# A change to a kernel

A Trainium2 kernel in raw Bass. Each change is traced through the code before it is run; then its result is given, and at the end why.

## The inputs

From the reference program:

~~~python
D_MODEL = 1024
BATCH = 1
SEQ = 512
DEPTH = 1
CHUNK = 64
D_MIX = D_MODEL
LRU_WIDTH = D_MIX // 4
LRU_HEADS = 4
LRU_HEAD_DIM = LRU_WIDTH // LRU_HEADS
CONV_WIDTH = 4
LRU_C = 8.0
FOX_WIDTH = D_MIX // 2
FOX_HEAD_DIM = 64
FOX_HEADS = FOX_WIDTH // FOX_HEAD_DIM
Q_BLOCK = 128
RWKV_WIDTH = D_MIX - LRU_WIDTH - FOX_WIDTH
RWKV_HEAD_DIM = 64
RWKV_HEADS = RWKV_WIDTH // RWKV_HEAD_DIM
DECAY_RANK = 32
AAA_RANK = 32
GATE_RANK = 64
N_GROUPS = 4
EXPERTS_PER_GROUP = 4
N_EXPERTS = N_GROUPS * EXPERTS_PER_GROUP
TOP_K = 2
D_EXPERT = 256
NORM_EPS = 1e-6
GN_EPS = 64e-5
LRU_COLS = 2 * LRU_WIDTH
FOX_COLS = 3 * FOX_WIDTH + FOX_HEADS
RWKV_COLS = 3 * RWKV_WIDTH + DECAY_RANK + AAA_RANK + GATE_RANK
D_IN = LRU_COLS + FOX_COLS + RWKV_COLS
DEPTH_2 = 2
CHUNK_2 = 128
RET_HEADS = 4
RET_QK_DIM = 128
RET_V_DIM = 256
RET_QK_WIDTH = RET_HEADS * RET_QK_DIM
RET_V_WIDTH = RET_HEADS * RET_V_DIM
GMLP_GROUPS = 4
GMLP_WIDTH = D_MODEL
GMLP_GROUP_DIM = GMLP_WIDTH // GMLP_GROUPS
def setup_inputs(seed=0):
    out = dict(first_inputs(seed))
    for name, value in second_inputs(seed + 1).items():
        if name != "x":
            out[name + "_2"] = value
    return out
def setup_inputs(seed=0):
    import zlib
    import numpy as np
    out = dict(_drawn_inputs(seed))
    spreads = {}
    factors = {'lru_ba': 8.0,
     'lru_bx': 8.0,
     'lru_norm_g': 3.165,
     'fox_qnorm_g': 3.039,
     'fox_knorm_g': 4.147,
     'fox_norm_g': 3.015,
     'rwkv_w2': 8.0,
     'rwkv_a0': 3.407,
     'rwkv_kk': 4.609,
     'rwkv_ka': 3.477,
     'rwkv_ln_g': 5.893,
     'rwkv_ln_b': 8.0,
     'norm2_g': 3.059,
     'router_gb': 3.899,
     'router_eb': 5.293,
     'b_ada_2': 3.19,
     'norm1_2': 8.0,
     'norm2_2': 6.185,
     'bs_gmlp_2': 4.513,
     'vnorm_gmlp_2': 28.388,
     'b_pool_2': 51.645,
     'pool_scale_2': 3.768,
     'final_norm_2': 7.975}
    for name, (base, spread) in spreads.items():
        noise = np.random.default_rng([zlib.crc32(name.encode()), seed]).standard_normal(out[name].shape)
        drawn = base * np.exp(spread * noise) if base else spread * noise
        out[name] = __import__('jax').numpy.asarray(drawn.astype(out[name].dtype))
    for name, factor in factors.items():
        out[name] = (out[name] * factor).astype(out[name].dtype)
    return out
~~~

## The kernel

This version passes the check below. Parts that the changes do not touch are left out, as marked.

~~~python
from contextlib import ExitStack, contextmanager
import concourse.bass as bass
import numpy as np
from concourse import mybir
F32 = mybir.dt.float32
F32R = mybir.dt.float32r
I32 = mybir.dt.int32
ALU = mybir.AluOpType
ACT = mybir.ActivationFunctionType
AX = mybir.AxisListType
P = 128
TOK = 512
TB = TOK // P
D = 1024
KT = D // P
SLAB_COLS = 256
SLAB = KT * SLAB_COLS
EPS = 1e-6
GN_EPS = 64e-5
TINY = 1e-36
IN1_PAIRS, OUT1_PAIRS = 6, 2
GROUPS, PER_GROUP = 4, 4
# ... lines 23 to 26 left out
W_COLS = GROUPS * PER_GROUP + 1
# ... lines 28 to 41 left out
CH = 64
NCH = TOK // CH
HEADS = 4
# ... lines 45 to 54 left out
V1, V1_COLS = _places([
# ... lines 56 to 83 left out
    def __call__(self, ins, sem=None, value=None):
# ... lines 85 to 99 left out
def build(nc, t):
    with ExitStack() as whole:
        def sb(name, shape, dt=F32, ctx=whole):
            return ctx.enter_context(nc.sbuf_tensor("sb_" + name, shape, dt))
        def over(name, base, skip, shape, dt=F32):
            return nc.alloc_sbuf_tensor_at("sb_" + name, shape, dt, offset=nc.lookup_mloc(base).addr + 4 * skip)
        def sem(name):
            return whole.enter_context(nc.semaphore(name))
# ... lines 108 to 112 left out
        w_hi = [sb(f"w_hi{j}", [P, SLAB], F32R) for j in range(2)]
        w_lo = [sb(f"w_lo{j}", [P, SLAB], F32R) for j in range(2)]
        T = sb("T", [P, 4, TOK])
        ident = sb("ident", [P, P])
        ones = sb("ones", [P, P])
        vec = sb("vec", [P, 512])
        mod = vec[:, V1_COLS:V1_COLS + ADA_COLS]
        pd = [whole.enter_context(nc.psum_tensor(f"pd{i}", [P, TOK], F32)) for i in range(4)]
        px = [whole.enter_context(nc.psum_tensor(f"px{i}", [P, TOK], F32)) for i in range(4)]
# ... lines 122 to 124 left out
        slab_done = [sem(f"slab_done{j}") for j in range(2)]
# ... lines 126 to 143 left out
        y_val, y_hi_ready, y_ready = sem("y_val"), sem("y_hi_ready"), sem("y_ready")
# ... lines 145 to 147 left out
        def inner(eng, count, first=0):
# ... lines 149 to 155 left out
        def split_next(act, m, j):
            split(act, m + j, 1 - j)
# ... lines 158 to 180 left out
        def slab_starts(pe, m, j):
            pe.wait_ge(w_lo_ready[j], m + 1)
            if not isinstance(m, int) or m > 0:
                pe.wait_ge(slab_out[j], m)
        def slab_rows(pe, m, j, hi, lo, ready=None):
            slab_starts(pe, m, j)
            for k in range(KT):
                if ready is not None:
                    pe.wait_ge(ready[0], ready[1] + k + 1)
                slab_piece(pe, j, k, hi, lo)
        def slab_piece(pe, j, k, hi, lo, at=None):
            for f in range(2):
                cols = slice(k * SLAB_COLS + f * P, k * SLAB_COLS + f * P + P)
# ... lines 194 to 197 left out
            if k == KT - 1:
                last.then_inc(slab_done[j], 1)
# ... lines 200 to 210 left out
        def token_piece(pe, j, b, hi, lo):
            toks = slice(b * P, (b + 1) * P)
            for n in range(KT // 2):
                k, cols = KT // 2 * j + n, slice(n * TOK, (n + 1) * TOK)
# ... lines 215 to 217 left out
            if b == TB - 1:
                last.then_inc(slab_done[j], 1)
            elif j == 1 and b == 1:
                last.then_inc(token_half, 1)
        def norm_squares(act, sq, parts):
            for n in parts:
                act.activation(sq[:, 2 * n:2 * n + 2], xT[:, 2 * n:2 * n + 2], ACT.Square).then_inc(norm_sq, 1)
# ... lines 225 to 228 left out
        def norm_roots(act, u):
            act.wait_ge(norm_sum, u + 1)
            act.activation(T[:, 0, 0:TB], px[0][:, 0:TB], ACT.Sqrt, bias=EPS, scale=1.0 / D).then_inc(norm_root, 1)
        def norm_hi_part(act, u, sq, shift, slab_behind=None, slab_out_raised=None):
            for k in range(KT):
                if k == 4 and slab_behind is not None:
                    act.wait_ge(raw_loaded[0], 16 * slab_behind + 16)
                    act.wait_ge(slab_done[0], slab_behind)
# ... lines 237 to 271 left out
        def slabs_to_x(pe, m, hi, lo, ready, u, sq, added, raised=None):
# ... lines 273 to 275 left out
            for f in range(2):
                for k in range(KT):
                    cols = slice(k * SLAB_COLS + f * P, k * SLAB_COLS + f * P + P)
# ... lines 279 to 286 left out
                last.then_inc(slab_done[1] if f else half_done, 1)
# ... lines 288 to 325 left out
        def raise_scalar(act, tiles, into, gain):
            for k in tiles:
                act.activation(into[:, k], xT[:, k], ACT.Identity, scale=gain(k)).then_inc(ahead_hi, 1)
        def raise_vector(dve, e, tiles, hi, lo, gain):
            for k in tiles:
                dve.wait_ge(ahead_hi, 8 * e + k + 1)
                dve.scalar_tensor_tensor(lo[:, k], xT[:, k], gain(k), hi[:, k].bitcast(F32), ALU.mult,
                                         ALU.subtract).then_inc(ahead_lo, 1)
# ... lines 334 to 343 left out
        def shift_vector(dve, v, shift):
            v(dve.tensor_copy(shift_parts[:, :, 0], shift))
            dve.tensor_tensor(shift_parts[:, :, 1], shift, shift_parts[:, :, 0].bitcast(F32),
                              ALU.subtract).then_inc(shift_ready, 1)
        def shift_keep(dve, e):
            dve.wait_ge(shift_done, e + 1)
            dve.tensor_copy(shift_row[0:2, :], px[1][0:2, 0:SLAB_COLS]).then_inc(shift_kept, 1)
        def ahead_product(dve, v, m, e):
# ... lines 352 to 354 left out
            dve.wait_ge(slab_done[0], m + 1)
# ... lines 356 to 372 left out
        def slabs_to_x_scalar(act, m, sq, u, rotated=False):
# ... lines 374 to 383 left out
            act.copy(by_half(w_hi[1], 0), by_half(raw[1], 0)).then_inc(half_split, 1)
            act.wait_ge(half_out, u - 2)
            act.activation(sq[:, 6], xT[:, 6], ACT.Square).then_inc(half_sq, 1)
            act.preload_act_table(ACT.Sqrt)
            act.wait_ge(slab_out[1], m + 2)
            act.activation(sq[:, 7], xT[:, 7], ACT.Square).then_inc(norm_sq, 1)
            norm_roots(act, u)
            act.copy(by_half(w_hi[1], 1), by_half(raw[1], 1)).then_inc(w_hi_ready[1], 1)
        def slabs_raised_scalar(act, m, sq, u, rotated, raised, gain):
# ... lines 393 to 403 left out
            act.activation(sq[:, 6], xT[:, 6], ACT.Square).then_inc(half_sq, 1)
# ... lines 405 to 407 left out
            act.activation(sq[:, 7], xT[:, 7], ACT.Square).then_inc(norm_sq, 1)
# ... lines 409 to 423 left out
        def norm_vector(dve, v, u, sq, gain, shift=None, m=None):
# ... lines 425 to 428 left out
        def norm_scaled(dve, u, sq, gain, shift=None, v=None, m=None):
# ... lines 430 to 452 left out
        Y = sb("Y", [P, KT, TOK])
        stage = ExitStack()
        M = sb("M", [P, 36, TOK], ctx=stage)
# ... lines 456 to 467 left out
        v_tok = M[:, 32:34].rearrange("p a (b c) -> p (a b) c", b=2)
        k_tok = M[:, 34:36].rearrange("p a (b c) -> p (a b) c", b=2)
        b_tok = M[:, 2:4].rearrange("p a (b c) -> p (a b) c", b=2)
        OT = M[:, 28:30]
        X, XT = (Y[:, n:n + 2].rearrange("p a (t n) -> p (a t) n", t=2) for n in (0, 4))
        S_old, W_sb, U_sb = Y[:, 0, 0:256], Y[:, 0, 256:512], Y[:, 1, 0:256]
        S_bd = (Y[:, 1, 256:512], Y[:, 2, 0:256])
        d_end = small[:, 0:16].rearrange("p (a b) -> p a b", a=2)
        lru_x, lru_g, lb_sum = M[:, 0:2], M[:, 14:16], M[:, 30:32]
        gelu = lru_g
        xc, li, la = Y[:, 6:8], M[:, 18:20], M[:, 16:18]
        lr, lb = W[:, 2:4], W[:, 8:10]
        lh = lr
        lru_sqr = W[:, 4:6]
# ... lines 482 to 488 stand in the diff
        ada_first = [M[:, 12 + 2 * n:14 + 2 * n].rearrange("p a n -> p (a n)") for n in range(ADA_SLOTS)]
        c_row_first = M[:, 18:20].rearrange("p a n -> p (a n)")
        def qz(h):
            return H[:, h]
        def kz(h):
            return xT[:, 4 + h // 2] if h % 2 == 0 else W[:, 12 + h // 2]
        def spare_row(h):
            return slice(64, 65) if h % 2 == 0 else slice(0, 1)
# ... lines 497 to 526 left out
        ln_mean, ln_cen, ln_sq, ln_var, ln_root, y_rwkv = (stage_sem(n) for n in (
# ... lines 528 to 537 left out
        fox_sq, fox_root, fox_scaled, fox_turned, y_fox, fl_in = (stage_sem(n) for n in (
            "fox_sq", "fox_root", "fox_scaled", "fox_turned", "y_fox", "fl_in"))
        qk_norm, sc_inv, o_out, o_late = (stage_sem(n) for n in ("qk_norm", "sc_inv", "o_out", "o_late"))
        def out_there(eng, n):
            if n < LATE:
                eng.wait_ge(o_out, n + 1)
            else:
                eng.wait_ge(o_late, n - LATE + 1)
# ... lines 546 to 551 left out
        qz_ones = stage_sem("qz_ones")
        LAST_LEVEL = TB * (INVERSE_LEVELS - 1)
        UNITS = [(h, qb) for qb in (3, 2, 1, 0) for h in range(8)]
        BESIDE = 4
        LATE = 16
        QK_AT = (4, 8, 12, 16)
        turn_bank, sum_bank, out_bank = (px[1], pd[3]), (px[2], px[3]), (px[3], pd[2])
        gate_bank = (px[1], px[3], pd[2], pd[3])
        seq_wu, seq_so = px[0], px[2]
        mixers = ExitStack()
        block = mixers.enter_context(nc.Block())
        @block.sync
        def _(sp):
            for n in range(4):
                sp.dma_start(xT[:, 2 * n:2 * n + 2], t["x"][:, 2 * n:2 * n + 2]).then_inc(x_loaded[n], 16)
            sp.dma_start(ones[:], t["ones"]).then_inc(vec_loaded, 16)
            sp.dma_start(ident[:], t["ident"]).then_inc(vec_loaded, 16)
            sp.dma_start(vec[:, 0:V1_COLS], t["vec1"]).then_inc(vec_loaded, 16)
# ... lines 570 to 603 left out
        def _(pool):
# ... lines 605 to 609 left out
            pool.wait_ge(slab_done[1], IN1_PAIRS)
# ... lines 611 to 619 left out
        def _(pe):
            pe.wait_ge(vec_loaded, 48)
            pe.wait_ge(squares_added, 4)
            token_sums(pe, M[:, 0], True, True).then_inc(norm_sum, 1)
# ... lines 624 to 844 left out
            pe.wait_ge(slab_out[0], IN1_PAIRS)
# ... lines 846 to 854 left out
            def seq_means():
                pe.wait_ge(seq_s_out, NCH + 1)
                pe.wait_ge(seq_o_out, NCH)
                for j in range(2):
                    pe.matmul((seq_wu, seq_so)[j][:], blk[:], OT[:, j], start=True, stop=True).then_inc(ln_mean, 1)
# ... lines 860 to 890 left out
            def scores(n):
# ... lines 892 to 896 left out
                if n == 0:
                    pe.wait_ge(slab_out[1], IN1_PAIRS)
# ... lines 899 to 905 left out
                pe.matmul(out[:, keys - P:keys], ident[:], maskneg, start=False, stop=True).then_inc(sc_done, 1)
# ... lines 907 to 926 left out
            def turn_block(i, bank):
                pe.wait_ge(fox_scaled, i + 1)
                for k in range(4):
                    last = pe.transpose(bank[:, k * P:(k + 1) * P], o_tok[i][:, k * P:(k + 1) * P], ident[:])
                last.then_inc(fox_turned, 1)
            for n in range(len(UNITS) + 3):
# ... lines 933 to 956 left out
                if n in (21, 24):
                    spread_ln((21, 24).index(n))
                if n in (26, 28):
                    i = (n - 26) // 2
                    pe.wait_ge(y_rwkv, i + 1)
                    turn_block(i, (seq_wu, seq_so)[i])
# ... lines 963 to 970 stand in the diff
            act.preload_act_table(ACT.Sqrt)
            for n in range(4):
                act.wait_ge(x_loaded[n], 16)
                norm_squares(act, M[:, 0:8], [n])
            split(act, 0, 0)
            norm_scalar(act, 0, M[:, 0:8], first=4)
# ... lines 977 to 979 left out
            def store(m, j, dst):
                act.wait_ge(slab_done[j], m + 1)
                for f in range(2):
                    last = act.copy(dst[:, f], pd[2 * j + f][:])
# ... lines 984 to 986 left out
            act.wait_ge(slab_done[0], 1)
            act.copy(A[:, 6], pd[0][:])
            act.wait_ge(fl_in, 1)
            act.activation(fl[0:8], pd[1][0:8], ACT.Identity,
                           bias=v1("fox_fb", rows=slice(0, 8))).then_inc(slab_out[0], 1)
# ... lines 992 to 994 left out
            act.copy(T[32:64, 3], A[32:64, 6]).then_inc(lora_in, 1)
            act.activation(T[64:128, 3], A[64:128, 6], ACT.Sigmoid).then_inc(lora_gate_in, 1)
            act.wait_ge(lora_w, 1)
            for j in range(2):
                act.activation(B_dec[:, j], px[j][:], ACT.Sigmoid, bias=v1("w0", j)).then_inc(dec_out, 1)
            act.wait_ge(lora_a, 1)
            for j in range(2):
                act.activation(B_a[:, j], px[2 + j][:], ACT.Sigmoid, bias=v1("a0", j)).then_inc(gate_a, 1)
# ... lines 1003 to 1005 left out
            for j in range(2):
                act.copy(g_out[:, j], px[j][:]).then_inc(gate_g, 1)
            for j in range(2):
                act.wait_ge(kk_raw, j + 1)
                act.activation(T[:, j], kk[:, j], ACT.Square).then_inc(kk_sq, 1)
            for j in range(2):
# ... lines 1012 to 1016 left out
                act.activation(QR[:, j, 0], b_s[:, j], ACT.Exp, scale=LOG_DECAY).then_inc(decays, 1)
            store(1, 0, A[:, 0:2])
            split(act, 2, 0)
            for j in range(2):
                act.wait_ge(kk_max, j + 1)
                act.activation(T[:, j], T[:, j], ACT.Ln).then_inc(kk_log, 1)
            for j in range(2):
                act.wait_ge(kk_log, j + 1)
                act.activation(T[:, j], T[:, j], ACT.Exp, scale=-0.5).then_inc(kk_root, 1)
# ... lines 1026 to 1039 left out
            def store_tokens(m, j):
                act.wait_ge(*((slab_done[1], m + 1) if j else (token_half, 1)))
# ... lines 1042 to 1044 left out
            def store_late(m, j, dst):
                act.wait_ge(slab_done[j], m + 1)
# ... lines 1047 to 1049 left out
            def store_gelu(m, j, dst):
                act.wait_ge(slab_done[j], m + 1)
# ... lines 1052 to 1062 left out
            def squares(p):
                if p >= 2:
                    act.wait_ge(qk_sum, p - 1)
                if p >= 4:
                    act.wait_ge(slab_out[p // 2 - 2], IN1_PAIRS - 1)
                act.activation(qk_square[:, p % 2], qk_tile(p), ACT.Square).then_inc(qk_sq, 1)
            def root_log(p):
# ... lines 1070 to 1072 left out
                act.activation(qk_rstd[:, p % 2], sum_bank[p % 2][:], ACT.Ln, bias=EPS,
                               scale=1.0 / 64).then_inc(qk_log, 1)
            def inverse_root(p):
                act.wait_ge(qk_log, p + 1)
                act.activation(qk_rstd[:, p % 2], qk_rstd[:, p % 2], ACT.Exp, scale=-0.5).then_inc(qk_scale, 1)
            for n in range(TB * INVERSE_LEVELS):
# ... lines 1079 to 1081 left out
                act.copy(YS[:, n % 2, 0:HEADS * CH], pd[n % 2][:, 0:HEADS * CH]).then_inc(ct_x_out, 1)
# ... lines 1083 to 1088 left out
                if n == 1:
# ... lines 1090 to 1095 left out
                    for j in range(2):
                        a(act.activation(soft[:, j:j + 1], small[:, 20 + j:21 + j], ACT.Identity,
                                         bias=small[:, 22 + j:23 + j]))
# ... lines 1099 to 1116 left out
            def gate(n):
                dst, bias = ((lr, "lru_ba"), (li, "lru_bx"))[n // 2]
                act.wait_ge(lru_gates, n + 1)
                act.activation(dst[:, n % 2], gate_bank[n][:], ACT.Sigmoid, bias=v1(bias, n % 2)).then_inc(lru_acts, 1)
            def heads(n):
# ... lines 1122 to 1124 left out
                act.copy(kz(2 * n + 1), k_att[:, n]).then_inc(qk_ready, 1)
            def lb_log(j):
                act.wait_ge(lru_b, j + 1)
                act.activation(lb_sum[:, j], lb[:, j], ACT.Ln, bias=1.0)
                act.activation(lb[:, j], lb[:, j], ACT.Ln, bias=TINY, scale=2.0).then_inc(lru_log, 1)
            def lb_root(j):
                act.wait_ge(lru_sqrt_in, j + 1)
                act.activation(lb[:, j], lb[:, j], ACT.Exp, scale=0.5).then_inc(lru_b, 1)
            def decay(j):
                act.wait_ge(lru_acts, 2)
                act.activation(la[:, j], lr[:, j], ACT.Exp, scale=small[:, 18 + j:19 + j])
                act.activation(lb[:, j], lr[:, j], ACT.Tanh, scale=small[:, 16 + j:17 + j]).then_inc(lru_b, 1)
# ... lines 1137 to 1148 left out
            def copy_turned(n):
                keys = (UNITS[n][1] + 1) * P
                act.wait_ge(sc_tr, n + 1)
                if n >= 4:
                    act.wait_ge(sc_pv, n - 3)
                act.copy(probsT[:, n % 4, 0:keys], turn_bank[n % 2][:, 0:keys]).then_inc(sc_tr_out, 1)
            def weighted_out(n):
                h, i = UNITS[n][0], n // 8
                if n < LATE:
                    act.wait_ge(sc_pv, n + 1)
# ... lines 1159 to 1165 stand in the diff
            def block_logs(i, count):
                act.wait_ge(fox_sq, i + count)
                act.activation(small[:, 48 + i:48 + i + count], small[:, 44 + i:44 + i + count], ACT.Ln, bias=EPS,
                               scale=1.0 / 512).then_inc(fox_log, 1)
            def block_inverses(i, count, logs):
                act.wait_ge(fox_log, logs)
                act.activation(small[:, 52 + i:52 + i + count], small[:, 48 + i:48 + i + count], ACT.Exp,
                               scale=-0.5).then_inc(fox_root, 1)
            for n in range(len(UNITS) + 4):
                if n < len(UNITS):
                    keys = (UNITS[n][1] + 1) * P
# ... lines 1177 to 1180 left out
                    act.activation(probs[:, n % 4, 0:keys], pd[n % 2][:, 0:keys], ACT.Exp,
                                   bias=small[:, 32 + n % 4:33 + n % 4],
                                   accum_out=small[:, 36 + n % 4:37 + n % 4]).then_inc(sc_exp, 1)
# ... lines 1184 to 1189 left out
                if n in (8, 9):
                    act.wait_ge(ln_cen, n - 7)
                    act.activation(ln_v[:, n - 8], ln_c[:, n - 8], ACT.Square).then_inc(ln_sq, 1)
# ... lines 1193 to 1202 left out
                if n in (12, 14):
                    j = (n - 12) // 2
                    act.wait_ge(lru_val, j + 1)
                    act.activation(lru_sqr[:, j], lh[:, j], ACT.Square).then_inc(lru_sq, 1)
                if n == 18:
                    act.wait_ge(sums_out, 1)
                    act.activation(small[:, 64:68], small[:, 64:68], ACT.Ln, bias=EPS, scale=1.0 / 256)
                    act.activation(small[:, 68:84], small[:, 68:84], ACT.Ln, bias=GN_EPS,
                                   scale=1.0 / CH).then_inc(sums_log, 1)
                if n == 19:
                    act.wait_ge(sums_log, 1)
                    act.activation(small[:, 64:84], small[:, 64:84], ACT.Exp, scale=-0.5).then_inc(ln_root, 1)
                if n == 20:
                    block_logs(0, 2)
                if n == 21:
                    block_inverses(0, 2, 1)
                if n == 24:
                    act.wait_ge(y_lru, 2)
                    split_next(act, IN1_PAIRS - 1, 1)
                if n == 28:
# ... lines 1223 to 1230 stand in the diff
            def ada_begin(n):
                    dve.wait_ge(ada_first_loaded[n % ADA_SLOTS], 16 * (n // ADA_SLOTS) + 16)
                    tile = ada_first[n % ADA_SLOTS]
                    dve.tensor_tensor_reduce(tile, tile, c_row_first, 1.0, 0.0, ALU.mult, ALU.add,
                                             mod[:, n:n + 1]).then_inc(ada_used, 1)
            sq = M[:, 0:8]
# ... lines 1237 to 1302 left out
            tiles = lambda ap: ap.rearrange("p (a b) -> p a b", a=HEADS)
# ... lines 1304 to 1332 left out
            def normalise(p):
                dve.wait_ge(qk_scale, p + 1)
                to, gain = (k_att[:, p], v1("fox_kn")) if p < 4 else (q_raw[:, p - 4], small[:, 30:31])
# ... lines 1336 to 1402 left out
            def chunk_s_out(c):
                dve.wait_ge(seq_s, c + 1)
                for j in range(2):
                    for u in range(2):
                        head, cols = slice(64 * u, 64 * u + 64), slice(j * P + 64 * u, j * P + 64 * u + 64)
# ... lines 1408 to 1412 left out
            dve.wait_ge(slab_out[0], IN1_PAIRS)
# ... lines 1414 to 1432 left out
            def ln_centre(j):
                dve.wait_ge(ln_mean, j + 1)
                v(dve.scalar_tensor_tensor(ln_c[:, j], (seq_wu, seq_so)[j][:], -1.0 / CH, OT[:, j], ALU.mult, ALU.add),
                  ln_cen, j + 1)
            def rwkv_out(j):
                dve.wait_ge(ln_spread, j + 1)
                v(dve.tensor_tensor(ln_p[:, j], ln_p[:, j], (seq_wu, seq_so)[j][:], ALU.mult))
                v(dve.tensor_tensor(Y[:, 6 + j], ln_p[:, j], bonus[:, j], ALU.add), y_rwkv, j + 1)
            def ln_scaled(j):
# ... lines 1442 to 1448 stand in the diff
                b = UNITS[8 * i][1]
                gain = vec[:, V1["fox_norm"]].unsqueeze(2).to_broadcast([P, 4, P])
                v(dve.tensor_tensor(Y[:, 2:6, b * P:(b + 1) * P], bank[:].rearrange("p (k n) -> p k n", k=4), gain,
                                    ALU.mult), y_fox, i + 1)
            def weighted_out(n):
                h, i = UNITS[n][0], n // 8
                dve.wait_ge(sc_pv, n + 1)
                dve.tensor_scalar(o_tok[i][:, h * CH:(h + 1) * CH], out_bank[n % 2][:, 0:CH],
                                  small[:, 40 + n % 4:41 + n % 4], None, ALU.mult).then_inc(o_late, 1)
            for n in range(len(UNITS) + 4):
                c = BESIDE + n
                if n < len(UNITS):
                    keys = (UNITS[n][1] + 1) * P
# ... lines 1462 to 1500 left out
                if n == 22:
                    dve.wait_ge(lru_spread, 1)
                    for j in range(2):
                        v(dve.scalar_tensor_tensor(Y[:, j], lh[:, j], v1("lru_norm", j), seq_so[:], ALU.mult,
                                                   ALU.mult), y_lru, j + 1)
                if n in (23, 26):
                    rwkv_out((23, 26).index(n))
                if n in (24, 25):
                    scale_block(n - 24)
                if n in (28, 30):
                    i = (n - 28) // 2
                    block_out(i, (seq_wu, seq_so)[i])
                if n == 31:
# ... lines 1514 to 1528 stand in the diff
        lay = sb("lay", [P, V2_COLS + ADA_COLS + 16])
        small2 = sb("small2", [P, 72])
        next_mod = sb("next_mod", [P, 16])
        shift_parts = sb("shift_parts", [P, KT, 2], F32R)
        shift_out = sb("shift_out", [P, 2])
        shift_row = sb("shift_row", [P, SLAB_COLS])
        V_tok = V[:].rearrange("p (b a) n -> p b (a n)", b=TB)
# ... lines 1536 to 1540 left out
        moe_raw = [raw[0][:], raw[1][:]] + [over(f"moe_raw{2 + n}", (y_hi, y_lo)[n // 2], (n % 2) * SLAB, [P, SLAB])[:]
# ... lines 1542 to 1553 left out
        hidT_hi = [over(f"hidT_hi{n}", T, TOK + 256 * n, [P, 256], F32R)[:] for n in range(2)]
        hidT_lo = [over(f"hidT_lo{n}", T, 2 * TOK + 256 * n, [P, 256], F32R)[:] for n in range(2)]
        x_hi, x_lo = (over(name, base, 0, [P, KT, TOK], F32R) for name, base in (("x_hi", V), ("x_lo", QK)))
# ... lines 1557 to 1561 left out
        ada_mid = [flat(tile) for tile in (QK[:, 0:2], QK[:, 2:4], O[:, 6:8], MG[:, 6:8])]
        c_row_mid = flat(O[:, 4:6])
        ada_late = [flat(V[:, 2 * n:2 * n + 2]) for n in range(ADA_RING)]
        c_row_late = flat(QK[:, 6:8])
        mod_part = small2[:, 8:8 + ADA_RING]
        cos, sin, decT, decq = MG[:, 0], MG[:, 1], MG[:, 2], MG[:, 3]
# ... lines 1568 to 1573 stand in the diff
        group_ready, group_sum, ranked_all, counted, pos_ready, place_ready = (sem(n) for n in (
            "group_ready", "group_sum", "ranked_all", "counted", "pos_ready", "place_ready"))
        table_ready, pos_turned, gathered, gath_out, comb_ready, weight_mm, weight_ready = (sem(n) for n in (
            "table_ready", "pos_turned", "gathered", "gath_out", "comb_ready", "weight_mm", "weight_ready"))
        moe_loaded = [sem(f"moe_loaded{n}") for n in range(MOE_RAW)]
        moe_hi, moe_lo, moe_used, moe_silu, moe_hid, moe_turned, moe_hT_hi, moe_hT_lo = (
# ... lines 1580 to 1604 left out
        def y_scalar(act, m, j, func, n, yb, vb):
            act.wait_ge(slab_done[j], m + 1)
            act.wait_ge(y_ready, yb + 2 * n - 2)
# ... lines 1608 to 1612 left out
            for f in range(2):
                act.wait_ge(y_val, vb + 2 * n + f + 1)
                act.copy(y_hi[:, bass.ds(2 * n + f, 1)], T[:, tj + f:tj + f + 1]).then_inc(y_hi_ready, 1)
# ... lines 1616 to 1620 left out
        def y_raised(act, vb):
            for f in range(2):
                act.wait_ge(y_val, vb + f + 1)
                act.copy(y_hi[:, f], T[:, f]).then_inc(y_hi_ready, 1)
        def y_vector(dve, v, m, j, value, n, yb, vb, tj=None, wait=None):
# ... lines 1626 to 1628 left out
                dve.wait_ge(*wait)
            tj = 2 * j if tj is None else tj
            for f in range(2):
                value(T[:, tj + f:tj + f + 1], f).then_inc(y_val, 1)
            for f in range(2):
                dve.wait_ge(y_hi_ready, yb + 2 * n + f + 1)
# ... lines 1635 to 1640 stand in the diff
        def round_vector(dve, src, yb):
            for k in range(KT):
                dve.wait_ge(y_hi_ready, yb + k + 1)
                dve.tensor_tensor(y_lo[:, k], src[:, k], y_hi[:, k].bitcast(F32), ALU.subtract).then_inc(y_ready, 1)
            dve.wait_ge(y_ready, yb + KT)
        def add_to_x(dve, v, m, j, tile, gate=None, half=None, between=None):
            if half is None:
                dve.wait_ge(slab_done[j], m + 1)
            for f in range(2):
                if half is not None:
                    dve.wait_ge(*((slab_done[j], m + 1) if f else (half_done, half)))
                to = xT[:, bass.ds(tile + 2 * j + f, 1)]
                bank = pd[2 * j + f][:].unsqueeze(1)
# ... lines 1654 to 1667 left out
        def _(sp):
# ... lines 1669 to 1678 left out
            sp.wait_ge(y_ready, KT)
# ... lines 1680 to 1682 left out
            for q in range(MOE_SLABS):
# ... lines 1684 to 1693 left out
                else:
                    for j in range(2):
                        sp.wait_ge(slab_done[j], LAYERS_AT)
# ... lines 1697 to 1702 left out
            def layer_loads(l, first):
# ... lines 1704 to 1714 left out
                sp.wait_ge(y_ready, Y_LAYERS + Y_PER_LAYER * l + Y_G + KT)
# ... lines 1716 to 1776 left out
        def _(pe):
            router_w = vec[:, V1["router_w"]].rearrange("p (k n) -> p k n", k=KT)
            blocks = [slice(b * P, (b + 1) * P) for b in range(TB)]
# ... lines 1780 to 1786 left out
            def turn_g(k):
                if k >= 2:
                    pe.wait_ge(h_ready, KT + k - 1)
                for b in range(TB):
                    last = pe.transpose(px[2 + k % 2][:, blocks[b]], MG[:, k, blocks[b]], ident[:])
                last.then_inc(ht_done, 1)
            def token_squares(pair, first):
                for f in range(2):
                    for b in range(TB):
                        last = pe.matmul(px[0][:, b:b + 1], pair[:, f, blocks[b]], ones[:, 0:1],
                                         start=(first and f + b == 0), stop=(not first and f == 1),
                                         skip_group_check=True)
                return last
# ... lines 1800 to 1806 stand in the diff
                    slab_piece(pe, j, k, y_hi, y_lo)
                for k in (2 * n - 2, 2 * n - 1):
                    logit_piece(k)
                for k in (2 * n - 2, 2 * n - 1):
                    turn_g(k)
                for k in range(5, KT):
                    slab_piece(pe, j, k, y_hi, y_lo)
# ... lines 1814 to 1870 left out
            def gate_up(x, part):
# ... lines 1872 to 1882 left out
                for n in range(4):
                    k = 4 * part + n
                    cols = slice(n * TOK, (n + 1) * TOK)
# ... lines 1886 to 1900 left out
            def down(x):
# ... lines 1902 to 1908 left out
                for kt in range(2):
                    hi, lo = hidT_hi[x % 2][:, kt * P:(kt + 1) * P], hidT_lo[x % 2][:, kt * P:(kt + 1) * P]
                    for n in range(2):
                        cols = slice(kt * D + n * TOK, kt * D + (n + 1) * TOK)
# ... lines 1913 to 1959 left out
            for l in range(LAYERS):
# ... lines 1961 to 1965 left out
                def branch(at, y_at):
                    with inner(pe, 4) as i:
                        slab_rows(pe, L + at + i, 0, h_hi, h_lo)
                        pe.wait_ge(y_ready, yb + y_at + KT)
# ... lines 1970 to 2041 left out
                def pool_slab(n):
# ... lines 2043 to 2046 left out
                    for gi in range(2):
                        for et in range(2):
                            out = (pd if gi == 0 else px)[2 * j + et][:]
                            for kt in range(2):
                                cols = slice((2 * gi + kt) * SLAB_COLS + et * P,
                                             (2 * gi + kt) * SLAB_COLS + et * P + P)
                                k = 2 * (2 * n + gi) + kt
                                pe.wait_ge(y_ready, yb + Y_PIN + k + 1)
# ... lines 2055 to 2057 left out
                    last.then_inc(slab_done[j], 1)
# ... lines 2059 to 2066 left out
                pe.wait_ge(y_ready, yb + Y_POUT + KT)
# ... lines 2068 to 2070 left out
                def up_down(q, last_group=False):
# ... lines 2072 to 2076 left out
                    else:
                        for n in range(4):
                            slab_rows(pe, at + n // 2, n % 2, h_hi, h_lo)
                    down_ready = (y_ready, yb + Y_FF + 8 * q)
                    if last_group:
                        slabs_to_x(pe, at + 2, y_hi, y_lo, down_ready, 4 + 2 * l, O, 4 * l + 6,
# ... lines 2083 to 2085 left out
                    else:
                        for n in range(4):
                            slab_rows(pe, at + 2 + n // 2, n % 2, y_hi, y_lo, down_ready if n == 0 else None)
                up_down(0)
                with inner(pe, FF_GROUPS - 1, 1) as q:
                    up_down(q)
                up_down(FF_GROUPS - 1, True)
# ... lines 2093 to 2099 stand in the diff
                    act.wait_ge(norm_added, 1)
                act.activation(sq_pairs[n], xT[:, 2 * n:2 * n + 2], ACT.Square).then_inc(norm_sq, 1)
            def keep_turned(k):
# ... lines 2103 to 2109 stand in the diff
                    square_pair(n - 1)
                    keep_turned(2 * n - 2)
                    keep_turned(2 * n - 1)
            square_pair(3)
            act.preload_act_table(ACT.Sqrt)
            keep_turned(6)
            keep_turned(7)
            act.wait_ge(norm_sum, 2)
            act.activation(token_rstd, px[0][:, 0:TB], ACT.Sqrt, bias=EPS, scale=1.0 / D).then_inc(norm_root, 1)
            def moe_split(q):
# ... lines 2120 to 2122 left out
                elif q < 2:
                    act.wait_ge(slab_done[q], LAYERS_AT)
                act.copy(moe_w_hi[q % MOE_W], moe_raw[q % MOE_RAW]).then_inc(moe_hi, 1)
# ... lines 2126 to 2128 left out
            for n in range(2 * KT):
                act.wait_ge(gathered, n + 1)
                act.copy((h_hi, h_lo)[n % 2][:, n // 2], pd[n % 4][:]).then_inc(gath_out, 1)
                if n == 3:
                    act.wait_ge(r_exp_in, 1)
                    act.activation(rt[:, 0:80], rt[:, 0:80], ACT.Exp).then_inc(r_exp, 1)
# ... lines 2135 to 2138 left out
            for x in range(EXPERT_STEPS + 1):
                if x:
# ... lines 2141 to 2143 left out
                    act.copy(hidT_hi[(x - 1) % 2], px[(x - 1) % 2][:, 0:256]).then_inc(moe_hT_hi, 1)
# ... lines 2145 to 2150 left out
                if x == EXPERT_STEPS - 1:
                    act.wait_ge(moe_acc, STAIRS - 1)
                    act.wait_ge(blk_lo, STAIRS - 1)
                    for b in range(TB - 1):
                        act.copy(acc_hi[:, b * D:(b + 1) * D], acc[:, b * D:(b + 1) * D]).then_inc(y_blk_hi, 1)
# ... lines 2156 to 2163 left out
                scale = weight[:, W_COLS - 1:W_COLS] if x < PER_GROUP else weight[:, bass.ds(s_at, 1)]
                act.activation(gated[x % 2], pd[x % 2][:, 0:256], ACT.Silu, scale=scale).then_inc(moe_silu, 1)
# ... lines 2166 to 2170 left out
                if x % PER_GROUP in (1, 2) and i < STAIRS:
# ... lines 2172 to 2177 left out
                    act.copy(sorted_blk[i % 2][:, half], src).then_inc((blk_hi, blk_lo)[half], 1)
            act.wait_ge(moe_acc, STAIRS)
            act.copy(acc_hi[:, 3 * D:4 * D], acc[:, 3 * D:4 * D]).then_inc(y_blk_hi, 1)
# ... lines 2181 to 2189 left out
            for l in range(LAYERS):
# ... lines 2191 to 2195 left out
                act.dma_start(MG[:, 2:4], t["decays"]).then_inc(tables_loaded, 16)
# ... lines 2197 to 2202 left out
                def angle_tables():
# ... lines 2204 to 2207 left out
                    act.activation(cos, turns, ACT.Sin, bias=0.5 * float(np.pi), scale=-1.0).then_inc(tables_ready, 1)
                def plain(m, j, k, func=ACT.Copy, scale=1.0, split_yet=True):
                    if split_yet:
                        split_next(act, m, j)
                    act.wait_ge(slab_done[j], m + 1)
# ... lines 2213 to 2215 left out
                def by_tokens(at, func, pairs_before, behind_first=None, behind_copies=None):
                    for n in range(2):
# ... lines 2218 to 2222 left out
                        for j in range(2):
                            act.wait_ge(*((slab_done[1], m + 1) if j else (token_half, pairs_before + n + 1)))
# ... lines 2225 to 2229 left out
                def round_value(k, yo, vo):
                    act.wait_ge(y_val, vb + vo + k + 1)
                    act.copy(y_hi[:, k], O[:, k]).then_inc(y_hi_ready, 1)
                def branch_gate(m):
                    split_next(act, m, 0)
                    act.wait_ge(slab_done[0], m + 1)
# ... lines 2236 to 2249 left out
                def head_norm(h):
                    act.wait_ge(ret_sum, 4 * l + h + 1)
                    act.activation(T[:, 2], px[2][:], ACT.Sqrt, bias=EPS, scale=1.0 / 256).then_inc(ret_root, 1)
# ... lines 2253 to 2255 left out
                for h in range(HEADS):
# ... lines 2257 to 2262 left out
                    for et in range(2):
                        act.copy(O[:, 2 * h + et], px[et][:]).then_inc(ret_stored, 1)
                    for et in range(2):
                        act.wait_ge(ret_stored, 8 * l + 2 * h + et + 1)
                        act.activation(T[:, et], O[:, 2 * h + et], ACT.Square).then_inc(ret_sq, 1)
                    act.wait_ge(slab_done[j], m + 1)
# ... lines 2269 to 2273 left out
                    act.copy(sum_hi[:], T[:, 0]).then_inc(ret_sum_hi, 1)
# ... lines 2275 to 2285 left out
                act.wait_ge(y_ready, yb + Y_G + KT)
# ... lines 2287 to 2290 left out
                act.activation(small2[:, 16:20], small2[:, 12:16], ACT.Sqrt, bias=EPS,
                               scale=1.0 / D).then_inc(vs_root, 1)
                with inner(act, 3) as i:
                    branch_gate(L + L_BR0 + 1 + i)
                for n in range(4):
# ... lines 2296 to 2299 left out
                    act.wait_ge(slab_done[j], m + 1)
# ... lines 2301 to 2316 left out
                def late_gate(i):
                    j, at = (0, m + i) if i < 3 else (1, m + 2)
                    act.wait_ge(slab_done[j], at + 1)
                    if i < 2:
                        split_front(act, m + i + 1, 4 * l + i + 2)
                        act.wait_ge(y_ready, yb + Y_PIN + 2 * i + 2)
# ... lines 2323 to 2327 left out
                def pool_out(n):
                    act.wait_ge(slab_done[1], m + n + 1)
                    if n:
                        act.wait_ge(y_ready, yb + Y_POUT + 4)
# ... lines 2332 to 2336 left out
                    for k in range(4):
                        act.wait_ge(y_val, vb + VAL_POUT + 4 * n + k + 1)
                        act.copy(y_hi[:, 4 * n + k], T[:, k]).then_inc(y_hi_ready, 1)
                def round_merged(i):
                    act.wait_ge(branch_part, 8 * l + 4 + i + 1)
                    for k in (2 * i, 2 * i + 1):
                        act.copy(h_hi[:, k], MG[:, k]).then_inc(y_hi_ready, 1)
# ... lines 2344 to 2380 left out
                up_down(FF_GROUPS - 1, True)
            u = 2 + 2 * LAYERS
            for a0, a1 in ((0, 2), (2, 4), (4, 6), (6, 7), (7, 8)):
                act.wait_ge(norm_val, 8 * u + a1)
                act.dma_start(t["out"][:, a0:a1], O[:, a0:a1]).then_inc(out_stored, 16)
            act.wait_ge(out_stored, 80)
# ... lines 2387 to 2393 stand in the diff
                                  ht_hi[:, :, k * P:(k + 1) * P].bitcast(F32), ALU.subtract).then_inc(h_ready, 1)
            for n in range(4):
                dve.wait_ge(x_loaded[n], 32)
                add_to_x(dve, v, IN1_PAIRS + n // 2, n % 2, 4 * (n // 2))
                for k in (2 * n, 2 * n + 1):
                    dve.tensor_scalar(MG[:, k], xT[:, k], v1("norm2", k), None, ALU.mult).then_inc(norm_val, 1)
# ... lines 2400 to 2459 left out
            def moe_rest(q):
                dve.wait_ge(moe_hi, q + 1)
                dve.tensor_tensor(moe_w_lo[q % MOE_W], moe_raw[q % MOE_RAW], moe_w_hi[q % MOE_W].bitcast(F32),
                                  ALU.subtract).then_inc(moe_lo, 1)
# ... lines 2464 to 2505 left out
            for x in range(EXPERT_STEPS + 1):
                if x:
                    dve.wait_ge(moe_hT_hi, x)
                    dve.tensor_tensor(hidT_lo[(x - 1) % 2], px[(x - 1) % 2][:, 0:256],
                                      hidT_hi[(x - 1) % 2].bitcast(F32), ALU.subtract).then_inc(moe_hT_lo, 1)
# ... lines 2511 to 2519 left out
                if x == EXPERT_STEPS - 1:
                    for b in range(TB - 1):
                        dve.wait_ge(y_blk_hi, b + 1)
                        dve.tensor_tensor(acc_lo[:, b * D:(b + 1) * D], acc[:, b * D:(b + 1) * D],
                                          acc_hi[:, b * D:(b + 1) * D].bitcast(F32), ALU.subtract).then_inc(y_blk_lo, 1)
# ... lines 2525 to 2541 left out
            dve.tensor_tensor(acc_lo[:, 3 * D:4 * D], acc[:, 3 * D:4 * D], acc_hi[:, 3 * D:4 * D].bitcast(F32),
                              ALU.subtract).then_inc(y_blk_lo, 1)
# ... lines 2544 to 2567 left out
            for l in range(LAYERS):
# ... lines 2569 to 2602 left out
                def remainders(tiles, y_at, lo=y_lo, hi=y_hi, src=O):
                    for k in tiles:
                        dve.wait_ge(y_hi_ready, y_at + k + 1)
                        dve.tensor_tensor(lo[:, k], src[:, k], hi[:, k].bitcast(F32),
                                          ALU.subtract).then_inc(y_ready, 1)
                    dve.wait_ge(y_ready, y_at + k + 1)
# ... lines 2609 to 2611 left out
                def squares_rest(h):
                    dve.wait_ge(ret_sum_hi, 4 * l + h + 1)
                    dve.tensor_tensor(sum_lo[:], T[:, 0], sum_hi[:].bitcast(F32), ALU.subtract).then_inc(ret_sum_lo, 1)
# ... lines 2615 to 2642 left out
                def branch_product(at, i, part=None):
                    m = L + at + i
                    dve.wait_ge(slab_out[0], m + 1)
                    dve.wait_ge(slab_done[1], m + 1)
# ... lines 2647 to 2685 left out
                for k in range(KT):
# ... lines 2687 to 2689 left out
                    bias = b_sgu[:, (k // 2) * P:(k // 2 + 1) * P].unsqueeze(1).to_broadcast([P, TB, P])
# ... lines 2691 to 2697 left out
                for g, w in enumerate(WIN):
# ... lines 2699 to 2705 left out
                    count = vec[:, V1["inv_count"]][:, 16 * g:16 * g + 16].unsqueeze(1).to_broadcast([P, 2, 16])
# ... lines 2707 to 2782 left out
    before, upto, eye = (a.astype(np.float32) for a in (cs < cq, cs <= cq, cs == cq))
# ... lines 2784 to 2813 left out
def lay_out(inputs):
# ... lines 2815 to 2831 left out
    for l in range(LAYERS):
        w = a["w_in_2"][l]
        cols = {n: (token_slabs if n in ("v", "vs") else slabs_of)(w[:, s:e]) for n, s, e in (
# ... lines 2835 to 2912 left out
~~~

## The check

Each version is built for the chip and then run in the instruction-level simulator with its race detector on. The run must end, and the outputs must be finite and agree with the reference within bounds. A version can fail by a data race, a semaphore race, a deadlock, NaN or inf, wrong values, a read of memory that it has not written, or a refusal by the build. The simulator fills memory that was never written with NaN and refuses most reads of bytes that still belong to an earlier tile.

## Change 1, to the kernel above

~~~diff
--- before.py
+++ after.py
@@ -482,7 +482,10 @@
         ln_c, ln_v, ln_p = M[:, 32:34], M[:, 34:36], M[:, 10:12]
         q_raw = T[:, 0:4]
         v_att, k_att = xT[:, 0:4], xT[:, 4:8]
-        o_tok, o_sq = [M[:, n] for n in (0, 1, 8, 9)], T[:, 2]
+        y_hi, y_lo, o_last = (over(name, M, n * TOK, [P, count, TOK], dt) for name, n, count, dt in (
+            ("y_hi", 16, KT, F32R), ("y_lo", 24, KT, F32R), ("o_last", 9, 1, F32)))
+        o_last = o_last[:, 0]
+        o_tok, o_sq = [M[:, n] for n in (0, 1, 8)] + [o_last], T[:, 2]
         qk_square, qk_rstd = Y[:, 2:4], Y[:, 6:8]
         fl_a, fl_b = M[0:8, 0], M[0:8, 1]
         probs, probsT = H[:, 12:16], M[:, 4:8]
@@ -963,8 +966,6 @@
                 if n == 32:
                     pe.wait_ge(y_fox, 1)
                     turn_block(2, seq_wu)
-            pe.wait_ge(y_fox, 2)
-            turn_block(3, seq_so)
         @block.scalar
         def _(act):
             a = steps["scalar"] = Steps(act, scalar_steps)
@@ -1159,7 +1160,7 @@
                     act.wait_ge(sc_inv, n + 1)
                     act.activation(o_tok[i][:, h * CH:(h + 1) * CH], out_bank[n % 2][:, 0:CH], ACT.Copy,
                                    scale=small[:, 40 + n % 4:41 + n % 4]).then_inc(o_out, 1)
-                if h == 7:
+                if h == 7 and i < TB - 1:
                     out_there(act, n)
                     act.activation(o_sq, o_tok[i], ACT.Square,
                                    accum_out=small[:, 44 + i:45 + i]).then_inc(fox_sq, 1)
@@ -1223,8 +1224,11 @@
                     block_logs(2, 1)
                 if n == 29:
                     block_inverses(2, 1, 2)
-            block_logs(3, 1)
-            block_inverses(3, 1, 3)
+                if n in (26, 27, 30, 31):
+                    k = {26: 0, 27: 1, 30: 6, 31: 7}[n]
+                    if k >= 6:
+                        act.wait_ge(y_rwkv, k - 5)
+                    act.copy(y_hi[:, k], Y[:, k]).then_inc(y_hi_ready, 1)
         @block.vector
         def _(dve):
             v = steps["vector"] = Steps(dve, vector_steps)
@@ -1442,7 +1446,7 @@
                 dve.scalar_tensor_tensor(ln_p[:, j], ln_c[:, j], v1("ln_g", j), g_out[:, j], ALU.mult, ALU.mult)
                 v(dve.scalar_tensor_tensor(bonus[:, j], bonus[:, j], v1("ln_b", j), g_out[:, j], ALU.add, ALU.mult))
             def scale_block(i):
-                dve.wait_ge(fox_root, (1, 1, 2, 3)[i])
+                dve.wait_ge(fox_root, (1, 1, 2)[i])
                 v(dve.tensor_scalar(o_tok[i], o_tok[i], small[:, 52 + i:53 + i], None, ALU.mult), fox_scaled, i + 1)
             def block_out(i, bank):
                 dve.wait_ge(fox_turned, i + 1)
@@ -1514,15 +1518,18 @@
                     scale_block(2)
                 if n == 34:
                     block_out(2, seq_wu)
-            scale_block(3)
-            block_out(3, seq_so)
+                if n in (29, 32):
+                    k = (29, 32).index(n)
+                    dve.wait_ge(y_hi_ready, k + 1)
+                    dve.tensor_tensor(y_lo[:, k], Y[:, k], y_hi[:, k].bitcast(F32),
+                                      ALU.subtract).then_inc(y_ready, 1)
+            dve.wait_ge(o_late, len(UNITS) - LATE)
         mixers.close()
         stage.close()
         nc.clear_and_free_semaphores(stage_sems)
         nc.all_engine_barrier()
-        y_hi = sb("y_hi", [P, KT, TOK], F32R)
-        y_lo = sb("y_lo", [P, KT, TOK], F32R)
-        V, QK, MG = (sb(n, [P, KT, TOK]) for n in ("V", "QK", "MG"))
+        V, QK, y_home, MG = (sb(n, [P, tiles, TOK]) for n, tiles in (("V", KT), ("QK", KT), ("y_home", 2 * KT), ("MG", KT)))
+        assert nc.lookup_mloc(y_home).addr == nc.lookup_mloc(y_hi).addr
         O = Y
         v2 = sb("v2", [P, LAYERS, V2_COLS])
         b_ada = sb("b_ada", [P, LAYERS * ADA_COLS])
@@ -1568,6 +1575,9 @@
         pos, ang, turns = MG[:, 4], MG[:, 5], MG[:, 6]
         SCT, KD, QD, ST, ST3 = MG[:, 4], MG[:, 5], MG[:, 6], MG[:, 7], T[:, 3]
         w_sgu, tri, b_sgu = QK[:, 5], QK[:, 6, 0:P], QK[:, 7]
+        last_sq, last_root, last_scaled, last_turned, last_out = (sem(n) for n in (
+            "last_sq", "last_root", "last_scaled", "last_turned", "last_out"))
+        last_logged = sem("last_logged")
         stage2_loaded = sem("stage2_loaded")
         route_loaded = sem("route_loaded")
         ht_done, logits, r_exp_in, r_exp = (sem(n) for n in ("ht_done", "logits", "r_exp_in", "r_exp"))
@@ -1635,6 +1645,13 @@
                 dve.tensor_tensor(y_lo[:, bass.ds(2 * n + f, 1)], T[:, tj + f:tj + f + 1],
                                   y_hi[:, bass.ds(2 * n + f, 1)].bitcast(F32), ALU.subtract).then_inc(y_ready, 1)
             dve.wait_ge(y_ready, yb + 2 * n + 2)
+        Y_ORDER = (0, 1, 6, 7, 2, 3, 4, 5)
+        last_sum, last_log, last_inv = (T[:, 0, n:n + 1] for n in range(3))
+        LAST_TOKENS = UNITS[-1][1]
+        def round_rest(dve, n):
+            dve.wait_ge(y_hi_ready, n + 1)
+            dve.tensor_tensor(y_lo[:, Y_ORDER[n]], Y[:, Y_ORDER[n]], y_hi[:, Y_ORDER[n]].bitcast(F32),
+                              ALU.subtract).then_inc(y_ready, 1)
         def round_scalar(act, src, yb):
             for k in range(KT):
                 act.copy(y_hi[:, k], src[:, k]).then_inc(y_hi_ready, 1)
@@ -1800,7 +1817,20 @@
             for n in range(4):
                 m, j = IN1_PAIRS + n // 2, n % 2
                 if n == 0:
-                    slab_rows(pe, m, j, y_hi, y_lo, (y_ready, 0))
+                    slab_starts(pe, m, 0)
+                    for i, k in enumerate(Y_ORDER):
+                        if i == 2:
+                            pe.wait_ge(last_scaled, 1)
+                            for f in range(4):
+                                last = pe.transpose(px[0][:, blocks[f]], o_last[:, blocks[f]], ident[:])
+                            last.then_inc(last_turned, 1)
+                        pe.wait_ge(y_ready, i + 1)
+                        for f in range(2):
+                            cols = slice(k * SLAB_COLS + f * P, k * SLAB_COLS + f * P + P)
+                            pe.matmul(pd[f][:], w_hi[0][:, cols], y_hi[:, k], start=(i == 0), stop=False)
+                            pe.matmul(pd[f][:], w_hi[0][:, cols], y_lo[:, k], start=False, stop=False)
+                            last = pe.matmul(pd[f][:], w_lo[0][:, cols], y_hi[:, k], start=False, stop=(i == KT - 1))
+                    last.then_inc(slab_done[0], 1)
                     continue
                 slab_starts(pe, m, j)
                 for k in range(5):
@@ -2093,7 +2123,15 @@
         @block.scalar
         def _(act):
             a = steps["scalar"].again(act)
-            round_scalar(act, Y, 0)
+            act.activation(T[:, 2], o_last, ACT.Square, accum_out=last_sum).then_inc(last_sq, 1)
+            act.wait_ge(last_sq, 1)
+            act.activation(last_log, last_sum, ACT.Ln, bias=EPS, scale=1.0 / 512).then_inc(last_logged, 1)
+            act.wait_ge(last_logged, 1)
+            act.activation(last_inv, last_log, ACT.Exp, scale=-0.5).then_inc(last_root, 1)
+            split_next(act, IN1_PAIRS, 0)
+            act.wait_ge(last_out, 1)
+            for n in range(4, KT):
+                act.copy(y_hi[:, Y_ORDER[n]], Y[:, Y_ORDER[n]]).then_inc(y_hi_ready, 1)
             def square_pair(n):
                 act.wait_ge(slab_out[n % 2], IN1_PAIRS + n // 2 + 1)
                 if n == 3:
@@ -2103,7 +2141,7 @@
                 act.wait_ge(ht_done, k + 1)
                 act.copy(ht_hi[:, :, k * P:(k + 1) * P], px[2 + k % 2][:].rearrange(
                     "p (b n) -> p b n", b=TB)).then_inc(norm_hi, 1)
-            for n in range(4):
+            for n in range(1, 4):
                 if n < 3:
                     split_next(act, IN1_PAIRS + n // 2, n % 2)
                 if n:
@@ -2387,7 +2425,17 @@
         @block.vector
         def _(dve):
             v = steps["vector"].again(dve)
-            round_vector(dve, Y, 0)
+            round_rest(dve, 2)
+            round_rest(dve, 3)
+            dve.wait_ge(last_root, 1)
+            dve.tensor_scalar(o_last, o_last, last_inv, None, ALU.mult).then_inc(last_scaled, 1)
+            dve.wait_ge(last_turned, 1)
+            gain = vec[:, V1["fox_norm"]].unsqueeze(2).to_broadcast([P, 4, P])
+            dve.tensor_tensor(Y[:, 2:6, LAST_TOKENS * P:(LAST_TOKENS + 1) * P],
+                              px[0][:].rearrange("p (k n) -> p k n", k=4), gain, ALU.mult).then_inc(last_out, 1)
+            for n in range(4, KT):
+                round_rest(dve, n)
+            dve.wait_ge(y_ready, KT)
             def turned_rest(k):
                 dve.wait_ge(norm_hi, KT + k + 1)
                 dve.tensor_tensor(ht_lo[:, :, k * P:(k + 1) * P], px[2 + k % 2][:].rearrange("p (b n) -> p b n", b=TB),
~~~

### Trace

1. Hunks in order.
- `y_hi` (M tiles 16-23), `y_lo` (24-31) and `o_last` (tile 9) become overlays on `M`; `o_tok[3]` is renamed to `o_last`.
- PE loses the `y_fox` 2 wait and `turn_block(3, seq_so)`.
- Scalar loses the square, log and inverse of block 3. It gains four `y_hi` copies (k 0, 1, 6, 7) at n 26, 27, 30, 31.
- Vector loses `scale_block(3)` and `block_out(3)`. It gains `y_lo` 0, 1 at n 29, 32 and a wait on `o_late`.
- `V`, `QK`, `y_home`, `MG` are allocated after `stage.close()`, with an address assert.
- Six semaphores and `Y_ORDER` are new.
- PE unrolls slab n = 0 in `Y_ORDER`, with four transposes into `px[0]`.
- Scalar and Vector finish block 3 and the remaining splits in the second block.

2. Addresses. Does `y_home` start at `y_hi`? `M` is 36 tiles above `Y`. After it is freed, `V` takes M tiles 0-7, `QK` 8-15, `y_home` 16-31, `MG` 32-39. The overlay is at `4 * skip` = 4*16*512 = 32768 bytes, which is 16 tiles of 2048 bytes, so the assert holds. `y_lo` is at tile 24, inside the 16 tiles of `y_home`. The total stays 40 tiles, the same as before, and `MG` keeps its address. `o_last` is tile 9, which is `QK[:, 1]`.

3. Who fills `o_last`? `o_tok[3]` is the same AP, shape [P, 512]. Units 24-31 are above `LATE` = 16, so Vector's `weighted_out` writes them in 64-column pieces, each with `.then_inc(o_late, 1)`. That gives 32-16 = 16 increments, and the new wait asks for `len(UNITS) - LATE` = 16. The barrier then puts Scalar's square after all of them. Every byte is written under that name.

4. Counts left behind. Scalar squares only i = 0..2, so `fox_sq` reaches 3 and `block_logs(2, 1)` waits for 3. `block_inverses(2, 1, 2)` waits `fox_log` 2: one increment from `block_logs(0, 2)`, one from `block_logs(2, 1)`. `fox_root` ends at 2, and `scale_block(2)` reads entry 2 of the tuple, which is 2. `turn_block(2)` waits `fox_scaled` 3. Nobody is left waiting for a removed increment. The last stage increments, `o_late` among them, are met by waits before the semaphores are cleared.

5. Early `y_hi` copies. Are `Y[:, 0]`, `Y[:, 1]` ready at n = 26, 27? Vector writes them at n = 22 with `y_lru` 1 and 2, and Scalar passed `act.wait_ge(y_lru, 2)` at n = 24. For k = 6 the wait is `y_rwkv` 1, for k = 7 it is 2, raised by Vector at n = 23 and 26. The reads are closed.

6. What do those writes overwrite? Tiles 16, 17 held `la`, which feeds the scan behind `lh`. `Y[:, 0:2]` is made from `lh`, so `y_lru` 2 covers it. `li` at 18, 19, `OT` at 28, 29 and `lb_sum` at 30, 31 are not touched in this block. The printed names `ln_p` (10, 11), `probsT` (4-7) and `ln_c`, `ln_v` (32-35) lie elsewhere. Tiles 22, 23 (written after `y_rwkv`) and 24, 25 (written at n 29, 32) belong to names in lines left out. That stays open, though the waits at k = 6, 7 sit behind the last printed readers of `bonus` and `ln_p` for that j.

7. Can the first block lock? Vector at n = 29 waits `y_hi_ready` 1 from Scalar's n = 26, and at n = 32 waits 2 from n = 27. Scalar at 30 and 31 waits on Vector's 23 and 26. All waits point to earlier trips, so no cycle.

8. Semaphore totals. `y_hi_ready`: 4 in block one (order 0, 1, 6, 7), 4 in block two, total 8. `y_ready`: 2, then `round_rest(2)`, `round_rest(3)`, then four more, total 8. Both equal what the old rounding gave, so base values such as `Y_LAYERS` hold. One engine increments each, and the Trainium skill describes the Scalar and Vector queues as strict FIFO. `round_rest(2)` waits 3 and treats k = 6, the third copy. PE at i waits `y_ready` i+1 and reads `Y_ORDER[i]`, matching piece by piece.

9. Second-block chain. Scalar squares `o_last` into `T[:, 2]` with `accum_out=last_sum`, waits `last_sq`, takes Ln, waits `last_logged`, takes Exp into `last_inv`. The waits are needed since the skill's VectorE page reports a stale ScalarE accumulator operand without a semaphore. Vector waits `last_root`, scales in place, raises `last_scaled`. PE transposes, raises `last_turned`. Vector writes `Y[:, 2:6, 0:128]` (the last unit has qb = 0) and raises `last_out`. Scalar copies k = 2..5, Vector subtracts, PE continues at i = 4. Bias and scale equal those of the removed block.

10. Does PE block the chain? At i = 0, 1 `y_ready` is already 2. At i = 2 it waits `last_scaled`, which needs Vector's two rests (`y_hi_ready` 3, 4, already raised) and Scalar's root. Neither needs PE. `split_next(act, IN1_PAIRS, 0)` now precedes the `last_out` wait. Could slab data for `raw[1]` be queued behind `sp.wait_ge(y_ready, KT)`? Ten lines of that queue before the wait are left out. Slab (6, 0) is already split at n = 24 of block one, so slab (6, 1) is next in the load order and its buffer was released early. No printed line makes a cycle.

11. Banks. Transposes fill all of `px[0]` while sums accumulate in `pd[0]`, `pd[1]`: different banks, so the open groups keep their bits. `start=(i == 0)` opens each bank once, `stop` falls at i = 7. `px[0]` was last read by `block_out(2)` before the barrier. The next PE write there is `token_squares`, after `y_ready` reaches 8, hence after `last_out`. Loop `range(1, 4)` omits only the n = 0 split, which was moved.

12. Does a second-block writer hit `QK[:, 1]` before PE has turned it? `ada_mid[0]` is `QK[:, 0:2]`, loaded by DMA. Its partner `c_row_mid` lies in `O[:, 4:6]`, which is `Y` and still read until `y_ready` 8, and other slots lie in `O[:, 6:8]` and `MG[:, 6:8]`, the latter filled by the norm2 products. That ring fits only a later time. `x_lo` on `QK` belongs to the layers. The issuing lines are left out; the printed ones show no early writer. `T[:, 0]` and `T[:, 2]` likewise have no printed early user.

13. Weighing. Counts, addresses, orders and operands agree. The riskiest new access is `o_last` living across the barrier in `QK[:, 1]`, guarded by `dve.wait_ge(o_late, len(UNITS) - LATE)` on one side and `last_scaled`/`last_turned` on the other. Remaining risk is in unseen owners of tiles 22-25 and unseen early writes to `V` or `QK`. The forecast is a pass.

Verdict before the run: it passes the check (chance of passing: 75 in 100).

### Result

The version passed the check. It also gave the right result on a Trainium2 chip.

## Why change 1 passed

A near version read memory that it had not written, or went out of bounds:

~~~text
RuntimeError: Attempt to read data for sbuf tensor sb_o_last_53 (id: 30) accessed memory that's potentially conflicting with
  - sb_M (line 103, 
~~~

From that version to this one (the hunks that bear on the fault; one other is left out):

~~~diff
--- before.py
+++ after.py
@@ -483,5 +483,8 @@
         q_raw = T[:, 0:4]
         v_att, k_att = xT[:, 0:4], xT[:, 4:8]
-        o_tok, o_sq = [M[:, n] for n in (0, 1, 8, 9)], T[:, 2]
+        y_hi, y_lo, o_last = (over(name, M, n * TOK, [P, count, TOK], dt) for name, n, count, dt in (
+            ("y_hi", 16, KT, F32R), ("y_lo", 24, KT, F32R), ("o_last", 9, 1, F32)))
+        o_last = o_last[:, 0]
+        o_tok, o_sq = [M[:, n] for n in (0, 1, 8)] + [o_last], T[:, 2]
         qk_square, qk_rstd = Y[:, 2:4], Y[:, 6:8]
         fl_a, fl_b = M[0:8, 0], M[0:8, 1]
@@ -559,8 +562,4 @@
         gate_bank = (px[1], px[3], pd[2], pd[3])
         seq_wu, seq_so = px[0], px[2]
-        y_hi_early, y_lo_early, o_last = (over(name, M, n * TOK, [P, count, TOK], dt) for name, n, count, dt in (
-            ("y_hi_early", 16, KT, F32R), ("y_lo_early", 24, KT, F32R), ("o_last", 9, 1, F32)))
-        o_last = o_last[:, 0]
-        LAST_TOKENS = UNITS[-1][1]
         mixers = ExitStack()
         block = mixers.enter_context(nc.Block())
@@ -1230,5 +1229,5 @@
                     if k >= 6:
                         act.wait_ge(y_rwkv, k - 5)
-                    act.copy(y_hi_early[:, k], Y[:, k]).then_inc(y_hi_ready, 1)
+                    act.copy(y_hi[:, k], Y[:, k]).then_inc(y_hi_ready, 1)
         @block.vector
         def _(dve):
@@ -1523,5 +1522,5 @@
                     k = (29, 32).index(n)
                     dve.wait_ge(y_hi_ready, k + 1)
-                    dve.tensor_tensor(y_lo_early[:, k], Y[:, k], y_hi_early[:, k].bitcast(F32),
+                    dve.tensor_tensor(y_lo[:, k], Y[:, k], y_hi[:, k].bitcast(F32),
                                       ALU.subtract).then_inc(y_ready, 1)
             dve.wait_ge(o_late, len(UNITS) - LATE)
@@ -1530,10 +1529,6 @@
         nc.clear_and_free_semaphores(stage_sems)
         nc.all_engine_barrier()
-        V, QK = (sb(n, [P, KT, TOK]) for n in ("V", "QK"))
-        y_hi = sb("y_hi", [P, KT, TOK], F32R)
-        y_lo = sb("y_lo", [P, KT, TOK], F32R)
-        MG = sb("MG", [P, KT, TOK])
-        for now, early in ((y_hi, y_hi_early), (y_lo, y_lo_early)):
-            assert nc.lookup_mloc(now).addr == nc.lookup_mloc(early).addr
+        V, QK, y_home, MG = (sb(n, [P, tiles, TOK]) for n, tiles in (("V", KT), ("QK", KT), ("y_home", 2 * KT), ("MG", KT)))
+        assert nc.lookup_mloc(y_home).addr == nc.lookup_mloc(y_hi).addr
         O = Y
         v2 = sb("v2", [P, LAYERS, V2_COLS])
~~~

The delicate place is `o_last`: filled in the first block and read after `stage.close()`. The simulator, by the message and the check's statement, tracks bytes by tensor name, not only by address.

Here `o_tok` is `[M[:, n] for n in (0, 1, 8)] + [o_last]`. Vector's `weighted_out` for units 24 to 31 therefore writes eight pieces of 64 columns, all 512, under the name that Scalar's Square later reads. `dve.wait_ge(o_late, len(UNITS) - LATE)` asks for 16, the full count, before the barrier.

The near version kept `o_tok` on `M[:, n] for n in (0, 1, 8, 9)` and made `o_last` a separate overlay of tile 9. The bytes were written as `M` and read as `o_last`; the message names exactly `sb_o_last_53` and `sb_M`. The read instruction is not named; it is likely the Square.

The near version also wrote `y_hi_early` and `y_lo_early` and read `y_hi` and `y_lo` later. That would likely have been refused next (not run). Now one name serves both blocks, `y_home` only reserves the space, and the assert ties its address to `y_hi`: tile 16, after `V` and `QK` take tiles 0 to 15. The early increments of 4 and 2, plus 4 and 6 later, make 8 and 8.

The trace in hindsight. The forecast was right. Step 3 decided it, with "Every byte is written under that name" and the recounted 16 increments; step 2 added the address match. 

Steps 4 (last stage increments met by waits), 6 (owners of tiles 22 to 25), 10 (the DMA queue before `sp.wait_ge(y_ready, KT)`), 11 (`token_squares` as next writer of `px[0]`) and 12 (no early writer of `QK`) rested partly on left-out lines. The pass settles those doubts for the simulator: no race, deadlock or conflicting read was reported. The separate chip run gave the right result.

To carry over. When a change keeps a tile alive past its allocation through an overlay, check that every producer writes it under the same tensor name that the later readers use, because matching addresses alone do not satisfy this simulator.
